# A change to a kernel

A Trainium2 kernel in raw Bass. Each change is traced through the code before it is run; then its result is given, and at the end why.

## The inputs

From the reference program:

~~~python
D_MODEL = 1024
BATCH = 1
SEQ = 256
DEPTH = 1
CHUNK = 64
Q_BLOCK = 128
EPS = 1e-6
MLA_HEADS = 8
QK_NOPE = 64
QK_ROPE = 32
QK_HEAD = QK_NOPE + QK_ROPE
V_HEAD = 64
Q_LORA = 256
KV_LORA = 128
ROPE_THETA = 10000.0
LRU_WIDTH = 1024
LRU_BLOCKS = 8
LRU_BW = LRU_WIDTH // LRU_BLOCKS
CONV_WIDTH = 4
LRU_C = 8.0
PEER_HEADS = 8
N_KEYS = 128
N_EXPERTS = N_KEYS * N_KEYS
PEER_DKEY = 256
PEER_HALF = PEER_DKEY // 2
PEER_TOPK = 16
TOKEN_BLOCK = 128
IN_COLS = Q_LORA + KV_LORA + QK_ROPE + 2 * LRU_WIDTH + 2 * D_MODEL
IN_SPLITS = [Q_LORA, Q_LORA + KV_LORA, Q_LORA + KV_LORA + QK_ROPE,
             Q_LORA + KV_LORA + QK_ROPE + LRU_WIDTH,
             Q_LORA + KV_LORA + QK_ROPE + 2 * LRU_WIDTH]
N_HEADS_ATTN = 8
HEAD_DIM = 64
ATTN_WIDTH = N_HEADS_ATTN * HEAD_DIM
MOBA_BLOCK = 256
MOBA_TOPK = 3
Q_CHUNK = 32
ROPE_THETA_2 = 500000.0
ROT_DIM = HEAD_DIM // 4
CONV_WIDTH_2 = 512
CONV_K = 3
N_BRANCH = 2
N_GROUPS = 4
EXPERTS_PER_GROUP = 8
TOPK_IN_GROUP = 2
N_MOD = 6
def setup_inputs(seed=0):
    out = dict(first_inputs(seed))
    for name, value in second_inputs(seed + 1).items():
        if name != "x":
            out[name + "_2"] = value
    return out
def setup_inputs(seed=0):
    import zlib
    import numpy as np
    out = dict(_drawn_inputs(seed))
    spreads = {}
    factors = {'norm1_g': 6.223,
     'q_a_norm_g': 8.0,
     'kv_a_norm_g': 8.0,
     'q_norm_g': 8.0,
     'k_norm_g': 8.0,
     'conv_b': 4.096,
     'b_rg': 8.0,
     'b_ig': 7.972,
     'norm2_g': 15.865,
     'g_norm1_2': 5.715,
     'g_norm2_2': 28.944,
     'g_q_2': 64.0,
     'g_k_2': 64.0,
     'conv_b_2': 64.0,
     'b_rg_2': 64.0,
     'b_re_2': 64.0}
    for name, (base, spread) in spreads.items():
        noise = np.random.default_rng([zlib.crc32(name.encode()), seed]).standard_normal(out[name].shape)
        drawn = base * np.exp(spread * noise) if base else spread * noise
        out[name] = __import__('jax').numpy.asarray(drawn.astype(out[name].dtype))
    for name, factor in factors.items():
        out[name] = (out[name] * factor).astype(out[name].dtype)
    return out
~~~

## The kernel

This version passes the check below. Parts that the changes do not touch are left out, as marked.

~~~python
import math
from contextlib import ExitStack
import numpy as np
import concourse.bass as bass
from concourse import mybir
from concourse.alu_op_type import AluOpType as ALU
F32 = mybir.dt.float32
I32 = mybir.dt.int32
U32 = mybir.dt.uint32
ACT = mybir.ActivationFunctionType
AX = mybir.AxisListType
P = 128
T = 256
TT = T // P
D = 1024
DC = D // P
# ... lines 17 to 23 left out
PH = 8
NKEY = 128
TOPK = 16
# ... lines 27 to 35 left out
NPAIR = TT * PH
KEY_OUT = -1.0e6
def columns_layout():
# ... lines 39 to 41 left out
    at, out = 0, {}
    for name, n in sizes:
        out[name] = (at, at + n)
        at += n
    return out, at
def rows_layout():
    sizes = [("q_norm_g", 96), ("k_norm_g", 96), ("g_q_2", 64), ("g_k_2", 64), ("b_rg_2", 4), ("gap", 4), ("b_re_2", 32)]
    at, out = 0, {}
    for name, n in sizes:
        out[name] = (at, at + n)
        at += n
    return out, at
def slabs_layout():
# ... lines 55 to 58 left out
    out += wide("in_mg2", "in_mg3", "ada4", "ada5", "ada6", "o_lru0", "ada8", "ada7", "ada9", "w_out1", "o_lru1", "w_out0", "ada10", "o_attn",
                "ada11", "w_query0") + [("keys", 2048)]
    out += wide("w_query1", "w_query2", "w_query3")
# ... lines 62 to 66 left out
def slab_of(a, name):
# ... lines 68 to 76 left out
    if name == "keys":
        return a["sub_keys"][0].transpose(3, 0, 1, 2).reshape(P, -1)
    if name in ("o_attn", "w_pa", "w_pb"):
        return block(a[{"o_attn": "w_o_attn", "w_pa": "w_pa_2", "w_pb": "w_pb_2"}[name]][0], 0, D)
# ... lines 81 to 84 left out
    for prefix, key, base in (("in_lx", "w_in", A0), ("in_lg", "w_in", A0 + D),
                              ("in_mg", "w_in", A0 + 2 * D), ("o_lru", "w_o_lru", 0), ("w_out", "w_out", 0),
                              ("w_query", "w_query", 0), ("in2_", "w_in_2", 0), ("w_o_2", "w_o_2", 0)):
# ... lines 88 to 91 left out
def constants():
# ... lines 93 to 115 left out
    at, where = 0, {}
    for name, a in parts:
        where[name] = (at, at + a.shape[1])
        at += a.shape[1]
    return where, np.ascontiguousarray(np.concatenate([np.asarray(a, np.float32) for _, a in parts], 1))
def attention_plan(tag, fill):
    out = [(f"{tag}qT{i}", "A" if i % 2 else "D", []) for i in range(8)]
    out.append((f"{tag}S0", "D", []))
    for h in range(HEADS):
        if h + 1 < HEADS:
            out.append((f"{tag}S{h + 1}", "D", []))
        if h < HEADS - 1:
            out += fill.get(h, [])
# ... lines 129 to 133 left out
    out += fill.get(HEADS - 1, [])
    out += [(f"{tag}O1", "D", [])] + fill.get(HEADS, []) + [(f"{tag}AT1", "A", [])] + fill.get(HEADS + 1, [])
# ... lines 136 to 146 left out
def make_plan():
    pl = [("ss1", "D", []), ("ss1r", "D", []), ("cq", "D", []), ("ckr", "D", ["in_small"]), ("lx0", "D", []), ("sscq", "D", [])]
    pl += [(f"lx{i}", "D", [f"in_lx{i // 2}"] if i % 2 else []) for i in range(1, 4)]
    pl += [(f"qp{t}{i}", "A", []) for t in range(2) for i in range(2)]
    pl += [(f"kv{t}{i}", "D", ["qkv"] if (t, i) == (1, 1) else []) for t in range(2) for i in range(2)]
    pl += [(f"lr{i}", "A", ["gates"] if i == 7 else []) for i in range(8)]
    pl += [(f"lg{i}", "A", [f"in_lg{i // 2}"] if i % 2 else []) for i in range(4)]
    pl += [(f"mg{i}", "A", [f"in_mg{i // 2}"] if i % 2 else []) for i in range(4)]
# ... lines 155 to 164 stand in the diff
    pl += [(f"zb{i}", "A", ["in2_4"] if i else []) for i in range(2)]
    pl += attention_plan("b", second_fill())
    pl += [(f"wa{i}", "D", ["w_pa"] if i == 3 else []) for i in range(4)]
    pl += [(f"wb{i}", "D", ["w_pb"] if i == 3 else []) for i in range(4)]
    pl += [("xq0", "D", []), ("xq1", "D", []), ("ss4a", "D", []), ("xr0", "D", ["w_o_20"]), ("xr1", "D", ["w_o_21"])]
    pl += [("rt0", "D", []), ("ss4b", "D", []), ("hu0", "A", []), ("hu1", "A", []), ("rt1", "D", []), ("hu2", "A", []), ("hu3", "A", [])]
    pl += [("pos", "D", []), ("cnt", "D", [])]
    return pl
# ... lines 173 to 179 stand in the diff
        if name in tail:
            banks.append(tail[name])
        elif name in split:
            banks.append(split[name])
        elif name[:3] == "acc":
            banks.append(int(name[3]))
        elif name[:2] in ("pq", "sc") and name[2:].isdigit():
            banks.append(4 + turn % 4)
            turn += 1
        else:
            banks.append(len(banks) % 8)
    before, last = [], {}
    for n, b in enumerate(banks):
        before.append(last.get(b))
        last[b] = n
    return banks, before
# ... lines 196 to 199 left out
def program(nc, g, out, ctx):
# ... lines 201 to 203 left out
    NCST = max(b for _, b in CST.values())
# ... lines 205 to 211 left out
    hT = sb("hT", [P, DC, T])
# ... lines 213 to 230 left out
    def view(at, n, pat=None, **kw):
        a = work[:, at:at + n]
# ... lines 233 to 248 left out
    ps = [ctx.enter_context(nc.psum_tensor(f"bank{i}", [P, 512], F32)) for i in range(8)]
    PLAN = make_plan()
    INDEX = {name: n for n, (name, _, _) in enumerate(PLAN)}
# ... lines 252 to 254 left out
    chunk_ready = sem("chunk_ready")
    emptied = {"A": sem("chunk_emptied_by_scalar"), "D": sem("chunk_emptied_by_vector")}
    def bank(name):
        return ps[BANK[INDEX[name]]]
    def wait_emptied(eng, name):
        n = INDEX[name]
        e = PLAN[n][1]
        eng.wait_ge(emptied[e], evacs(e, n))
    NORMS = {n: i + 1 for i, n in enumerate(("n1", "lora", "aqk", "n2a", "n2b", "n3a", "n3b", "bqk", "n4a", "n4b"))}
    H_BASE = (0, DC, 3 * DC, 5 * DC)
    def tile(t):
        return slice(t * P, (t + 1) * P)
    def cols_of(w, a, b):
        return w[:, a:b].rearrange("(c p) n -> p c n", p=P)
    def slab3(c, n):
        return lambda s: s[:, 0:c * n].rearrange("p (c n) -> p c n", n=n)
# ... lines 271 to 274 left out
    slot_of.update({"ada4": 3, "ada5": 4, "ada6": 5, "o_lru0": 3, "ada8": 0, "ada7": 4, "ada9": 5, "w_out1": 1, "o_lru1": 4, "w_out0": 0,
                    "ada10": 2, "o_attn": 5, "ada11": 2, "w_query0": 2, "keys": 3, "w_query1": NSLOT + 3, "w_query2": 0, "w_query3": 1})
# ... lines 277 to 291 left out
    for n, (name, _) in enumerate(SL):
        slab_before.append(last_in.get(SLOT[n]))
# ... lines 294 to 303 left out
    WEIGHT_SETS = [(m0, m1, m2), (m3, m4, m5), (NSLOT + 1, NSLOT, NSLOT + 3)]
    FIRST_BLOCKS, PER_ROUND, STATIC_ROUNDS = 6, 6, 5
    LAST_PAIR = NEXP // 2 - 1
    def loaded_for(kind, k):
        first, second, third = WEIGHT_SETS[kind]
        v1 = (16 if kind == 2 else loads_of_slot[first]) + 16 * k
        v3 = loads_of_slot[third] + 16 * (k if kind else k - 1)
        return [v1, loads_of_slot[second], v3]
    def static_block(b):
        if b == 2:
            return (NSLOT, NSLOT + 1, NSLOT + 3), [16, 16, loads_of_slot[NSLOT + 3]]
        slots, values = WEIGHT_SETS[b % 3], loaded_for(b % 3, b // 3)
        if b == 3:
            return (slots[0], slots[1], SPREAD), [values[0], values[1], 48]
        if b == 0:
            values = [loads_of_slot[slot] for slot in slots]
        return slots, values
    DOTTED = [f"ada{i}" for i in range(12)] + [f"bda{i}" for i in range(4, 12)]
    RING = ring_layout()
    piece_loaded = [[sem(f"ada{i}_piece{q}_loaded") for q in range(4)] for i in range(len(PIECED))]
    small_loaded = [sem(f"in_small_half{q}_loaded") for q in range(2)]
    slab_loaded = [sem(f"slab{i}_loaded") for i in range(NSLOT + 4)]
# ... lines 326 to 347 left out
    y_ready, x_ready, x_part = sem("y_ready"), sem("x_ready"), sem("x_part_ready")
# ... lines 349 to 404 left out
    sc = view(0, 4096, "p (h n) -> p h n", h=PH)
    qT = view(9240, 1024, "p (b n) -> p b n", b=2)
# ... lines 407 to 409 left out
    sc_flat = view(0, 4096)
    cand = view(6168, 256)
    hot = view(6424, 512, "p (s k j) -> p s k j", s=2, k=TOPK)
    stage = view(6936, 256)
    diag = view(7192, NROW * P, "p (k n) -> p k n", k=NROW)
    eidx = view(8216, NPAIR * TOPK, "p (b n) -> p b n", b=NPAIR).bitcast(I32)
    gsoft = view(8472, NPAIR * TOPK, "p (b n) -> p b n", b=NPAIR)
    gsum = view(8728, 2 * NPAIR, "p (b n) -> p b n", b=NPAIR)
    stop_ = view(8760, 32, "p (g k) -> p g k", g=2)
    itop = view(8792, 32, "p (g k) -> p g k", g=2).bitcast(U32)
    itopf = view(8824, 32, "p (g k) -> p g k", g=2)
    best = view(8856, 16)
    bpos = view(8872, 16).bitcast(U32)
    bhalf = view(8888, 32, "p (s n) -> p s n", s=2).bitcast(U32)
    bhalff = view(8920, 32, "p (s n) -> p s n", s=2)
    ihalf = view(8952, 32, "p (s n) -> p s n", s=2)
    dots = view(8984, 32)
# ... lines 427 to 434 stand in the diff
    top8 = view(6232, 32, "p (a t n) -> p a t n", a=2, t=TT)
    idx8 = view(6264, 32, "p (a t n) -> p a t n", a=2, t=TT).bitcast(U32)
    idxf = view(6296, 32, "p (a t n) -> p a t n", a=2, t=TT)
    gmask = view(6328, 8, "p (t n) -> p t n", t=TT)
    emask = view(6336, 64, "p (t n) -> p t n", t=TT)
    gate2v = view(6400, 16, "p (t n) -> p t n", t=TT)
    assign = view(6416, 64, "p (t n) -> p t n", t=TT)
# ... lines 442 to 465 left out
    placeT = view(2048, 512, "p (b n) -> p b n", b=2)
    y4s = view(0, 2048, "p (b n) -> p b n", b=2)
    outT = hT[:, :, :]
    hT_flat = hT[:, :, :].rearrange("p c t -> p (c t)")
    def w2_part(slot, j):
        if slot != SPREAD:
            return slot_view(slot)[:, j * D:(j + 1) * D]
# ... lines 473 to 479 stand in the diff
        sp.dma_start(crow[:, :], g["c_row"].partition_broadcast(P)).then_inc(c_in, 16)
        for n, (name, words) in enumerate(SL):
            if slab_before[n] in slab_done:
                sp.wait_ge(chunk_ready, slab_done[slab_before[n]] + 1)
            if slab_before[n] in DOTTED:
                sp.wait_ge(dots_done, DOTTED.index(slab_before[n]) + 1)
            if name == "ada1":
# ... lines 487 to 494 left out
            if name == "w_query1":
                sp.wait_ge(ring_done, 4 * len(RING))
            if name == "in2_0":
                sp.wait_ge(row_in[5], 16 * NPAIR * TOPK // NROW)
            if name == "in2_1":
                for k in range(NROW):
                    sp.wait_ge(row_in[k], 16 * NPAIR * TOPK // NROW)
            if name in late[4:6]:
                sp.wait_ge(chunk_ready, INDEX["acc3"] + 1)
            if name == "moe2_w1":
                sp.wait_ge(chunk_ready, INDEX["bS7"] + 1)
            if name == "moe2_w3":
                sp.wait_ge(chunk_ready, INDEX["xr1"] + 1)
# ... lines 508 to 540 left out
        sp.wait_ge(chunk_ready, INDEX["hu3"] + 1)
# ... lines 542 to 569 left out
    def _(pe):
        def begin(name):
            n = INDEX[name]
            if BEFORE[n] is not None:
                wait_emptied(pe, PLAN[BEFORE[n]][0])
            return ps[BANK[n]]
        def slab(name):
            n = SLAB_AT[name]
            pe.wait_ge(slab_loaded[SLOT[n]], slab_value[n])
            return slot_view(SLOT[n])
        def done(ins):
            ins.then_inc(chunk_ready, 1)
        def keep_running(name, count, moving=cst[:, 0:512]):
            n = INDEX[name]
            if BEFORE[n] is not None:
                wait_emptied(pe, PLAN[BEFORE[n]][0])
            for _ in range(count):
                nc.tensor.matmul(ps[BANK[n]][:, :], zero, moving, start=True, stop=True)
        def feature_pair(name, w, f0, rhs, nk, fresh=None):
            b = begin(name)
            for t in range(2):
                for k in range(nk):
                    if fresh is not None and t == 0:
                        pe.wait_ge(h_ready, H_BASE[fresh] + k + 1)
                    last = nc.tensor.matmul(b[:, t * T:(t + 1) * T], w[:, k, f0 + t * P:f0 + (t + 1) * P],
                                            rhs(k) if callable(rhs) else rhs[:, k, :], start=(k == 0), stop=(k == nk - 1))
            done(last)
        def turn4(name, src, ready=None):
            b = begin(name)
# ... lines 599 to 603 left out
        def sum_squares(name, n):
            b = begin(name)
# ... lines 606 to 610 left out
        def tile_features(b, w, f0, f1, rhs, nk):
            for f in range(f0, f1):
# ... lines 613 to 615 left out
        def attention(tag, hd, nth, fill):
            for i in range(8):
                t, grp = divmod(i, 4)
                b = begin(f"{tag}qT{i}")
# ... lines 620 to 624 left out
            def scores(h):
                b = begin(f"{tag}S{h}")
# ... lines 627 to 631 left out
            def weighted(grp):
                b = begin(f"{tag}O{grp}")
# ... lines 634 to 647 left out
            for h in range(HEADS):
# ... lines 649 to 654 left out
                b = begin(f"{tag}PT{h}")
# ... lines 656 to 669 left out
        b = begin("ss1")
# ... lines 671 to 677 left out
        b = begin("ss1r")
# ... lines 679 to 684 left out
        w = slab3(8, A0)(slabs[:, SLOT[SLAB_AT["in_small"]], :])
        b = begin("cq")
        for t in range(2):
            for k in range(DC):
# ... lines 689 to 692 left out
                last = nc.tensor.matmul(b[:, t * T:(t + 1) * T], w[:, k, t * P:(t + 1) * P], hT[:, k, :], start=(k == 0), stop=(k == DC - 1))
        done(last)
        b = begin("ckr")
        for k in range(DC):
            nc.tensor.matmul(b[:, 0:T], w[:, k, QC:QC + KVC], hT[:, k, :], start=(k == 0), stop=(k == DC - 1))
        wl = slab3(8, 512)(slab("in_lx0"))
        bl = begin("lx0")
        for t in range(TT):
            for k in range(DC):
                last = nc.tensor.matmul(b[:, T + t * KRC:T + (t + 1) * KRC], hT[:, k, t * P:(t + 1) * P],
# ... lines 703 to 705 left out
                last = nc.tensor.matmul(bl[:, t * T:(t + 1) * T], wl[:, k, t * P:(t + 1) * P], hT[:, k, :], start=(k == 0), stop=(k == DC - 1))
        done(last)
        b = begin("sscq")
# ... lines 709 to 712 left out
        for i in range(1, 4):
            feature_pair(f"lx{i}", slab3(8, 512)(slab(f"in_lx{i // 2}")), T * (i % 2), hT, DC)
        pe.wait_ge(lora_ready, 1)
        s = slab("qkv")
        wq = slab3(2, 768)(s)
        for t in range(TT):
            for i in range(2):
                b = begin(f"qp{t}{i}")
# ... lines 721 to 724 left out
        for t in range(TT):
            for i in range(2):
                b = begin(f"kv{t}{i}")
                done(nc.tensor.matmul(b[:, :], ckv[:, t * P:(t + 1) * P], s[:, 1536 + i * 512:2048 + i * 512],
                                      start=True, stop=True))
        s = slab("gates")
        for c in range(DC):
            b = begin(f"lr{c}")
# ... lines 733 to 737 left out
        for i in range(4):
            feature_pair(f"lg{i}", slab3(8, 512)(slab(f"in_lg{i // 2}")), T * (i % 2), hT, DC)
        for i in range(4):
            feature_pair(f"mg{i}", slab3(8, 512)(slab(f"in_mg{i // 2}")), T * (i % 2), hT, DC)
        def beside(h):
            if h < 4:
                feature_pair(f"mg{4 + h}", slab3(8, 512)(slab(f"in_mg{2 + h // 2}")), T * (h % 2), hT, DC)
            elif h < HEADS:
# ... lines 746 to 748 left out
                b = begin(f"yla{i}")
                w = slab3(8, 512)(slab(f"o_lru{i // 2}"))
                for q in range(2):
                    for k in range(DC):
                        f0 = (2 * (i % 2) + q) * P
                        last = nc.tensor.matmul(b[:, q * P:(q + 1) * P], w[:, k, f0:f0 + P], gate4[:, 0, k, :], start=(k == 0), stop=(k == DC - 1))
                done(last)
        attention("a", HD1, 0, beside)
        def recurrent(name, f0, f1):
            return tile_features(bank(name), slab3(8, 512)(slab(f"o_lru{name[3]}")), f0, f1, lambda k: gate4[:, 1, k, :], DC)
        w_attn = slab3(4, 1024)(slab("o_attn"))
        def attended(letter, t):
            for i in range(2):
                done(tile_features(begin(f"ya{letter}{i}"), w_attn, 4 * i, 4 * i + 4, lambda k: attT[:, k, tile(t)], 4))
        attended("a", 0)
        begin("ylb0")
        recurrent("ylb0", 0, 1)
        pe.wait_ge(y_ready, 1)
        def out_features(b, t, d0, d1, name="w_out"):
            for d in range(d0, d1):
                w = slab3(8, 512)(slab(f"{name}{d // 4}"))
                for k in range(DC):
                    y = yT4[t][:, k, :] if name == "w_out" else yT[k // 2][:, k % 2, tile(t)]
                    last = nc.tensor.matmul(b[:, (d % 4) * P:(d % 4 + 1) * P], w[:, k, (d % 4) * P:(d % 4 + 1) * P], y,
                                            start=(k == 0), stop=(k == DC - 1))
            return last
        def sum_tile(t, n=1):
            b = begin(f"ss{n + 1}{'ab'[t]}")
# ... lines 777 to 782 left out
        for i in range(2):
            done(out_features(begin(f"xa{i}"), 0, 4 * i, 4 * i + 4))
# ... lines 785 to 787 left out
        def query(h, a=0, z=2 * DC):
            w = slab3(8, 512)(slab(f"w_query{h // 2}"))
            b = begin(f"pq{h}") if a == 0 else bank(f"pq{h}")
            for q in range(a, z):
                p, k = divmod(q, DC)
                f0 = T * (h % 2) + p * P
                last = nc.tensor.matmul(b[:, p * T:(p + 1) * T], w[:, k, f0:f0 + P], hT[:, k, :], start=(k == 0), stop=(k == DC - 1))
            if z == 2 * DC:
                done(last)
        def key_scores(h):
            keys = slab3(16, P)(slab("keys"))
            wait_emptied(pe, f"pq{h}")
            b = begin(f"sc{h}")
            for t in range(TT):
                for p in range(2):
                    q = 2 * t + p
                    last = nc.tensor.matmul(b[:, q * P:(q + 1) * P], qT[:, h % 2, p * T + t * P:p * T + (t + 1) * P],
                                            keys[:, 2 * h + p, :], start=True, stop=True)
            done(last)
        w0 = slab3(8, 512)(slab("w_query0"))
        halves = [begin("pqa"), begin("pqb")]
        for k in range(DC):
            pe.wait_ge(h_ready, H_BASE[1] + k + 1)
            for p in range(2):
                last = nc.tensor.matmul(halves[p][:, 0:P], w0[:, k, p * P:(p + 1) * P], hT[:, k, 0:P], start=(k == 0), stop=(k == DC - 1))
                if k == DC - 1:
                    done(last)
        begin("ylb1")
        recurrent("ylb1", 0, 1)
        first_keys = slab3(16, P)(slab("keys"))
        def first_scores(name, h, q):
            b = begin(name)
            for p in range(2):
                last = nc.tensor.matmul(b[:, p * P:(p + 1) * P], q[p], first_keys[:, 2 * h + p, :], start=True, stop=True)
            done(last)
        def turn_tokens(i):
# ... lines 824 to 836 stand in the diff
        first_scores("sca", 0, [qE[:, 0, p, :] for p in range(2)])
        turn_tokens(0)
        turn_tokens(1)
        tile_query("pqd", 1, 0)
        recurrent("ylb1", 1, 3)
        wait_emptied(pe, "pqd")
        first_scores("scd", 1, [qE[:, 1, p, :] for p in range(2)])
        done(recurrent("ylb1", 3, 4))
        attended("b", 1)
        def open_sums(names):
            for name, i in names:
# ... lines 848 to 856 stand in the diff
                ins = nc.tensor.matmul(ps[2 * t + c // 4][:, (c % 4) * P:(c % 4 + 1) * P], row_at[k][:, D + c * P:D + (c + 1) * P], diag[:, k, :],
                                       start=False, stop=last_of_tile and c % 4 == 3)
                if c == 0 and n == FIRST_CLOSED + 1:
                    done(ins)
                if c == 3 and last_of_tile:
                    done(ins)
            if t == 1 and last_of_tile:
                done(ins)
            else:
                ins.then_inc(row_free[k], 1)
        FIRST_CLOSED = NPAIR * TOPK - TOPK
        for m in range(NPAIR):
            for r in range(TOPK):
                n = m * TOPK + r
# ... lines 871 to 902 stand in the diff
            for k in range(DC):
                if k == 4 and between is not None:
                    between()
                if fresh is not None:
                    pe.wait_ge(h_ready, H_BASE[fresh] + DC * t + k + 1)
                last = nc.tensor.matmul(b[:, :], hT[:, k, t * P:(t + 1) * P], w[:, k, :], start=(k == 0), stop=(k == DC - 1))
            done(last)
# ... lines 910 to 915 left out
        for n, kind in enumerate(("zx", "zb")):
            for i in range(2):
                feature_pair(f"{kind}{i}", slab3(8, 512)(slab(f"in2_{3 + n}")), T * i, hT, DC)
        def beside(h):
            if h < 2:
                feature_pair(f"zc{h}", slab3(8, 512)(slab("in2_5")), T * h, hT, DC)
            else:
                feature_pair(f"zg{h - 2}", slab3(8, 512)(slab(f"in2_{6 + (h - 2) // 2}")), T * (h % 2), hT, DC)
        attention("b", HD2, 1, beside)
        w = slab3(4, 1024)(slab("w_pa"))
# ... lines 926 to 928 left out
        w = slab3(4, 1024)(slab("w_pb"))
        for i in range(4):
            feature_pair(f"wb{i}", w, T * i, zb, 4)
        pe.wait_ge(y_ready, 3)
        for i in range(2):
            done(out_features(begin(f"xq{i}"), 0, 4 * i, 4 * i + 4, "w_o_2"))
        b = begin("xr0")
        out_features(b, 1, 0, 2, "w_o_2")
        sum_tile(0, 3)
        done(out_features(bank("xr0"), 1, 2, 4, "w_o_2"))
        done(out_features(begin("xr1"), 1, 4, 8, "w_o_2"))
        def route_tile(t):
            b = begin(f"rt{t}")
            for k in range(DC):
                pe.wait_ge(h_ready, H_BASE[3] + DC * t + k + 1)
                last = nc.tensor.matmul(b[:, 0:NROUTE], hT[:, k, tile(t)], wroute[:, k, :], start=(k == 0), stop=(k == DC - 1))
            done(last)
        def turn_routed(i):
            t, half = divmod(i, 2)
            turn4(f"hu{i}", lambda q: hT[:, 4 * half + q, tile(t)])
# ... lines 949 to 957 left out
        b = begin("pos")
        before = K("before")
# ... lines 960 to 962 left out
        b = begin("cnt")
        nc.tensor.matmul(b[:, 0:32], ones, assign[:, 0, :], start=True, stop=False)
        done(nc.tensor.matmul(b[:, 0:32], ones, assign[:, 1, :], start=False, stop=True))
        A, B, Cb, Db = ps[4], ps[5], ps[6], ps[7]
# ... lines 967 to 990 left out
        def expert_block(n1, par, slots, values, first=False, ahead=False):
            s1, s3, s2 = slots
            v1, v3, v2 = values
            ws = [slab3(8, 512)(slot_view(s1)), slab3(8, 512)(slot_view(s3))]
# ... lines 995 to 1011 left out
            if first:
                for c in range(4):
                    nc.tensor.matmul(ps[c][:, :], zero, cst[:, 0:512], start=True, stop=False)
            elif not ahead:
# ... lines 1016 to 1035 left out
        for b in range(FIRST_BLOCKS):
            slots, values = static_block(b)
            expert_block(b + 1, b % 2, slots, values, first=b == 0, ahead=b >= 4)
# ... lines 1039 to 1059 left out
    def _(act):
        A = nc.scalar.activation
        def take(name):
            act.wait_ge(chunk_ready, INDEX[name] + 1)
            return bank(name)
        def freed(ins):
            ins.then_inc(emptied["A"], 1)
# ... lines 1067 to 1077 left out
        def modulated(n, t=None):
            shift = mod[:, n // 2, 24 * (n % 2):24 * (n % 2) + DC]
            cut = slice(0, T) if t is None else tile(t)
            for c in range(DC):
                act.wait_ge(scaled_ready, H_BASE[n] + DC * (t or 0) + c + 1)
                A(hT[:, c, cut], hT[:, c, cut], ACT.Identity, bias=shift[:, c:c + 1]).then_inc(h_ready, 1)
# ... lines 1084 to 1090 left out
        def attention_rest(tag, hd, nth, fill):
            scale = hd ** -0.5
            for i in range(1, 8, 2):
                t, grp = divmod(i, 4)
                b = take(f"{tag}qT{i}")
                freed(A(qkT[0:hd, grp * 4:grp * 4 + 4, t * P:(t + 1) * P],
                        b[0:hd, :].rearrange("p (h t) -> p h t", h=4), ACT.Copy))
# ... lines 1098 to 1102 left out
            def heads_turned(grp):
                b = take(f"{tag}AT{grp}")
                freed(A(attT[:, 2 * grp:2 * grp + 2, :], b[:, :].rearrange("p (c t) -> p c t", c=2), ACT.Copy))
            soft_head(0)
            for h in range(HEADS):
# ... lines 1108 to 1111 left out
                freed(A(ptb[:, h % 4, :], take(f"{tag}PT{h}")[:, 0:3 * P], ACT.Copy))
# ... lines 1113 to 1130 left out
        for t in range(TT):
            for i in range(2):
                b = take(f"qp{t}{i}")
                freed(A(qk1[:, t, 4 * i:4 * i + 4, :], b[:, 0:384].rearrange("p (h d) -> p h d", h=4), ACT.Copy))
# ... lines 1135 to 1166 left out
        act.wait_ge(dots_done, DOTTED.index("ada11") + 1)
        A(crow[:, :], crow2, ACT.Copy).then_inc(silu_ready, 1)
        def squares_tile(t, n=1):
            for i in range(2):
                act.wait_ge(x_part, 4 * (n - 1) + 2 * t + i + 1)
                squares = sq4[:, t, 4 * i:4 * i + 4, :] if n == 1 else sqt[:, 4 * i:4 * i + 4, tile(t)]
                A(squares, xT[:, 4 * i:4 * i + 4, tile(t)], ACT.Square).then_inc(square_ready, 1)
        squares_tile(0)
# ... lines 1175 to 1181 stand in the diff
        def soft(m):
            act.wait_ge(best_ready, m + 1)
            A(gsoft[:, m, :], gsoft[:, m, :], ACT.Exp, accum_out=gsum[:, m, 0:1]).then_inc(best_exp, 1)
        for p, name in enumerate(("pqa", "pqb")):
            freed(A(qE[:, 0, p, :], take(name)[:, 0:P], ACT.Copy))
        freed(A(stage, take("sca")[:, 0:2 * NKEY], ACT.Copy))
        for i in range(2):
            freed(A(htok1[:, 0, i * 512:(i + 1) * 512], take(f"ht{i}")[:, :], ACT.Copy))
# ... lines 1190 to 1228 stand in the diff
                    root(NORMS["n3a"], P)
                if m == NPAIR - 1 and r == 10:
                    modulated(2, 0)
                act.wait_ge(dot_ready, n + 1)
                link(A(gact[:, col:col + 1], dots[:, col:col + 1], ACT.Gelu_apprx_tanh))
                link(A(wexp[:, col:col + 1], gact[:, col:col + 1], ACT.Copy, scale=gsoft[:, m, r:r + 1]))
                if n >= NROW:
                    act.wait_ge(row_free[k], n // NROW)
                A(diag[:, k, :], ident, ACT.Copy, scale=wexp[:, col:col + 1]).then_inc(diag_ready, 1)
            if 1 <= m < NPAIR - 2:
                soft(m + 2)
# ... lines 1240 to 1242 left out
        for t in range(TT):
            freed(A(qk2[:, t, 0:8, :], take(f"zq{t}")[:, :].rearrange("p (h d) -> p h d", h=8), ACT.Copy))
            freed(A(vv[:, t, :], take(f"zv{t}")[:, :], ACT.Copy))
        qk_squares("b", HD2, 1)
        for dst, kind in ((zx, "zx"), (zb, "zb")):
            for i in range(2):
                freed(A(dst[:, 2 * i:2 * i + 2, :], take(f"{kind}{i}")[:, :].rearrange("p (c t) -> p c t", c=2), ACT.Copy))
# ... lines 1250 to 1254 left out
        def tokens_out(i):
            freed(A(htok[:, i // 2, (i % 2) * 512:(i % 2 + 1) * 512], take(f"hu{i}")[:, :], ACT.Copy))
# ... lines 1257 to 1271 left out
        A(xts[:, 0, :, :, :], ps[7][:, T:2 * T].rearrange("p (c a s) -> p c a s", c=4, a=2), ACT.Copy).then_inc(xt_out, 1)
        def expert_block(n1, par):
            act.wait_ge(m_w13, n1)
            A(hps[:, :], ps[4][:, :], ACT.Copy).then_inc(hp_out, 1)
# ... lines 1276 to 1280 left out
            A(xts[:, 1 - par, :, :, :], ps[7][:, T:2 * T].rearrange("p (c a s) -> p c a s", c=4, a=2), ACT.Copy)\
                .then_inc(xt_out, 1)
            A(placeT[:, par, :], ps[7][:, 0:T], ACT.Copy).then_inc(placeT_out, 1)
            act.wait_ge(m_w2, n1 * 2 - 1)
            A(y4s[:, par, 0:512], ps[4][:, :], ACT.Copy).then_inc(y0_out, 1)
# ... lines 1286 to 1293 left out
    def _(pool):
        pool.wait_ge(chunk_ready, INDEX["lx3"] + 1)
# ... lines 1296 to 1303 left out
        for m in range(NPAIR):
            pool.wait_ge(index_ready, 1 if m == 0 else m + 2)
            for r in range(TOPK):
                n = m * TOPK + r
# ... lines 1308 to 1310 left out
                if n == 3:
                    pool.wait_ge(slab_loaded[SLOT[SLAB_AT["o_lru1"]]], slab_value[SLAB_AT["o_lru1"]])
                    pool.wait_ge(chunk_ready, INDEX["ylb1"] + 1)
                if n == 5:
                    pool.wait_ge(chunk_ready, INDEX["yab1"] + 1)
                if n == 6:
                    pool.wait_ge(slab_loaded[SLOT[SLAB_AT["o_attn"]]], slab_value[SLAB_AT["o_attn"]])
# ... lines 1318 to 1323 left out
    def _(dve):
# ... lines 1325 to 1330 left out
        def take(name):
            dve.wait_ge(chunk_ready, INDEX[name] + 1)
            return bank(name)
        def freed(name, ins):
            ins.then_inc(emptied["D"], 1)
            dve.wait_ge(emptied["D"], evacs("D", INDEX[name]))
# ... lines 1337 to 1351 left out
        def scaled(n, rstd=rst[:, 0:T], t=None):
            cut = slice(0, T) if t is None else tile(t)
            for c in range(DC):
                V.scalar_tensor_tensor(out=hT[:, c, cut], in0=xT[:, c, cut], scalar=amul[:, n, c:c + 1], in1=rstd,
# ... lines 1356 to 1358 left out
        def amuls(n, gname):
            b, k = divmod(n, 2)
            link(V.scalar_tensor_tensor(out=amul[:, n, :], in0=mod[:, b, 24 * k + 8:24 * k + 16], scalar=1.0, in1=C(gname),
                                        op0=ALU.add, op1=ALU.mult))
        def slab_dots(name, a=0, z=4):
            n = SLAB_AT[name]
            b, at = (0, 4 * int(name[3:])) if name[0] == "a" else (1, 4 * int(name[3:]))
# ... lines 1366 to 1368 left out
            for q in range(a, z):
# ... lines 1370 to 1372 left out
                ins = V.tensor_tensor_reduce(out=w, in0=w, in1=crow[:, :], scale=1.0, scalar=0.0, op0=ALU.mult, op1=ALU.add,
                                             accum_out=mod[:, b, at + q:at + q + 1])
# ... lines 1375 to 1378 left out
        def ring_dots(count):
            for _ in range(count):
                j = ring_at[0]
                ring_at[0] += 1
                at = 4 * int(RING[j // 4][3:]) + j % 4
# ... lines 1384 to 1386 left out
                V.tensor_tensor_reduce(out=w, in0=w, in1=crow2, scale=1.0, scalar=0.0, op0=ALU.mult, op1=ALU.add,
                                       accum_out=mod[:, 1, at:at + 1]).then_inc(ring_done, 1)
# ... lines 1389 to 1418 left out
        def attention(tag, hd, nth, bound, fill):
            scale = hd ** -0.5
            for i in range(0, 8, 2):
                t, grp = divmod(i, 4)
                b = take(f"{tag}qT{i}")
                freed(f"{tag}qT{i}", V.tensor_copy(qkT[0:hd, grp * 4:grp * 4 + 4, t * P:(t + 1) * P],
# ... lines 1425 to 1569 left out
        def recurrence_gate(c):
            dve.wait_ge(emptied["A"], evacs("A", INDEX[f"lr{c}"]))
# ... lines 1572 to 1630 left out
        V.nop().then_inc(y_ready, 1)
# ... lines 1632 to 1673 left out
        def route(m, part):
            n = [0 if part == 0 else 7]
            def then(ins, plain=False):
                n[0] += 1
                ins.then_inc(route_step, 1)
                dve.wait_ge(route_step, (FIRST_ROUTE + (m - 1) * ROUTE if m else 0) + n[0])
                if plain:
                    V.tensor_copy(carrier, zero[:, 0:1])
            def top16(lists):
                for half in range(2):
                    a, z = 8 * half, 8 * half + 8
                    ins = [V.max(out=v[:, a:z], in_=src) for v, x, src in lists][-1]
                    then(ins, plain=True)
                    ins = [V.max_index(out=x[:, a:z], in_max=v[:, a:z], in_values=src) for v, x, src in lists][-1]
                    then(ins, plain=half == 0)
                    if half == 0:
                        ins = [V.match_replace(out=src, in_to_replace=v[:, a:z], in_values=src, imm_value=-BIG)
                               for v, x, src in lists][-1]
                        then(ins, plain=True)
            at = (2 * PAIRS[m][1] + PAIRS[m][0]) * 256
            if part == 1:
                second_half(m, then, top16)
                assert n[0] == (ROUTE if m else FIRST_ROUTE), n[0]
                return
            then(V.tensor_copy(stage, sc_flat[:, at:at + 256]) if m else V.nop(), plain=True)
            top16([(stop_[:, q, :], itop[:, q, :], stage[:, q * NKEY:(q + 1) * NKEY]) for q in range(2)])
            V.tensor_copy(itopf[:, :, :], itop[:, :, :])
            then(V.tensor_tensor(cand.rearrange("p (a b) -> p a b", a=TOPK),
                                 stop_[:, 0, :].unsqueeze(2).to_broadcast([P, TOPK, TOPK]),
                                 stop_[:, 1, :].unsqueeze(1).to_broadcast([P, TOPK, TOPK]), ALU.add), plain=True)
            assert n[0] == 7, n[0]
        def second_half(m, then, top16):
# ... lines 1706 to 1708 left out
            def decode(a, z):
# ... lines 1710 to 1712 left out
                for q in range(2):
                    ins = V.tensor_tensor(hot[:, q, a:z, :], bhalff[:, q, a:z].unsqueeze(2).to_broadcast([P, z - a, TOPK]),
                                          K("iota32")[:, 0:TOPK].unsqueeze(1).to_broadcast([P, z - a, TOPK]), ALU.is_equal)
                then(ins)
                for q in range(2):
                    ins = V.tensor_tensor(hot[:, q, a:z, :], hot[:, q, a:z, :], itopf[:, q, :].unsqueeze(1).to_broadcast([P, z - a, TOPK]),
# ... lines 1719 to 1721 left out
                then(V.scalar_tensor_tensor(out=ihalf[:, 0, a:z], in0=ihalf[:, 0, a:z], scalar=float(NKEY), in1=ihalf[:, 1, a:z],
                                            op0=ALU.mult, op1=ALU.add))
                V.tensor_copy(eidx[:, m, a:z], ihalf[:, 0, a:z]).then_inc(index_ready, 1)
            def weigh():
                V.tensor_tensor(gsoft[:, m, :], best, best[:, 0:1].to_broadcast([P, TOPK]), ALU.subtract).then_inc(best_ready, 1)
            if m == 0:
# ... lines 1728 to 1732 left out
                decode(8, TOPK)
            else:
                top16([(best, bpos, cand)])
                weigh()
                decode(0, TOPK)
# ... lines 1738 to 1741 left out
        def row_dot(m, r):
            n = m * TOPK + r
            k, col = r % NROW, n % 32
            dve.wait_ge(row_in[k], (n // NROW + 1) * 16)
            V.tensor_tensor_reduce(out=row_at[k][:, 0:D], in0=row_at[k][:, 0:D], in1=htok1[:, PAIRS[m][0], :], scale=1.0, scalar=0.0,
                                   op0=ALU.mult, op1=ALU.add, accum_out=dots[:, col:col + 1]).then_inc(dot_ready, 1)
        wait_emptied(dve, "sca")
        route(0, 0)
        route(0, 1)
        recurrent_part(1)
        gates(0)
        attended_part("b", 1, 0)
        attended_part("b", 1, 1)
        V.nop().then_inc(y_ready, 1)
        wait_emptied(dve, "scd")
        route(1, 0)
        for m in range(NPAIR):
# ... lines 1759 to 1784 stand in the diff
                if m == NPAIR - 1 and r == 7:
                    norm_var(0, 2)
                if m == NPAIR - 1 and r == 9:
                    norm_rest(0, 2)
                row_dot(m, r)
            if m < NPAIR - 1:
                gates(m + 1)
# ... lines 1792 to 1832 left out
        V.nop().then_inc(y_ready, 1)
# ... lines 1834 to 1998 left out
~~~

## The check

Each version is built for the chip and then run in the instruction-level simulator with its race detector on. The run must end, and the outputs must be finite and agree with the reference within bounds. A version can fail by a data race, a semaphore race, a deadlock, NaN or inf, wrong values, a read of memory that it has not written, or a refusal by the build. The simulator fills memory that was never written with NaN and refuses most reads of bytes that still belong to an earlier tile. The race detector takes semaphore waits and drains, with what follows from them, as order. Queue order serves between TensorE's matmuls and transposes, except in the row-tile case below; on another engine it does not order a compute instruction's write after an earlier compute instruction's read, whatever the distance. It also counts as data races, when nothing orders them, two engines on one PSUM bank and 32-partition quadrant, reads included; two matmuls from different row tiles of one tiling mode into one bank and quadrant; and two Pool instructions in which different Q7 cores both read or both write the same 16 partitions, the cores being counted from each operand's start partition. A wait on an engine's compute instruction covers its earlier compute instructions. Most reads of SBUF or PSUM bytes last written under another tensor's name are refused, padding included.

## Change 1, to the kernel above

~~~diff
--- before.py
+++ after.py
@@ -155,10 +155,11 @@
     pl += attention_plan("a", first_fill())
     pl += [("yaa0", "D", []), ("yaa1", "D", []), ("xa0", "D", []), ("xa1", "D", []), ("ss2a", "D", []), ("ylb0", "D", ["o_lru0"])]
     pl += [("pqa", "A", []), ("pqb", "A", []), ("sca", "A", []), ("ht0", "A", []), ("ht1", "A", []), ("pqd", "A", []), ("scd", "A", [])]
-    pl += [("ylb1", "D", ["o_lru1"]), ("yab0", "D", []), ("yab1", "D", ["o_attn"]), ("xb0", "D", ["w_out0"]), ("xb1", "D", ["w_out1"])]
+    pl += [("ylb1", "D", ["o_lru1"]), ("yab0", "D", []), ("yab1", "D", ["o_attn"])]
+    pl += [("pqf", "A", []), ("scf", "A", []), ("pqg", "A", []), ("scg", "A", []), ("xb0", "D", ["w_out0"]), ("xb1", "D", ["w_out1"])]
     pl += [("ss2b", "D", []), ("pqc", "A", []), ("ht2", "A", []), ("ht3", "A", []), ("scc", "A", []), ("pqe", "A", ["w_query0"]), ("sce", "A", [])]
-    for h in range(2, PH):
-        pl += [(f"pq{h}", "A", [f"w_query{h // 2}"] if h % 2 else []), (f"sc{h}", "A", ["keys"] if h == PH - 1 else [])]
+    pl += [("pq4", "A", []), ("sc4", "A", []), ("pq5", "A", ["w_query2"]), ("sc5", "A", []), ("pq12", "A", []), ("sc12", "A", [])]
+    pl += [("pq6", "A", []), ("sc6", "A", []), ("pq13", "A", ["w_query1"]), ("sc13", "A", []), ("pq7", "A", ["w_query3"]), ("sc7", "A", ["keys"])]
     pl += [("acc0", "D", []), ("acc1", "D", []), ("ss3a", "D", []), ("acc2", "D", []), ("acc3", "D", []), ("ss3b", "D", [])]
     pl += [("zq0", "A", []), ("zk0", "D", []), ("zv0", "A", []), ("zq1", "A", ["in2_0"]), ("zk1", "D", ["in2_1"]), ("zv1", "A", ["in2_2"])]
     pl += [(f"zx{i}", "A", ["in2_3"] if i else []) for i in range(2)]
@@ -173,7 +174,7 @@
 def bank_plan(plan):
     banks, turn = [], 2
     split = {"yaa0": 4, "yaa1": 5, "xa0": 0, "xa1": 1, "ss2a": 7, "ylb0": 6, "pqa": 3, "pqb": 4, "sca": 5, "ht0": 6, "ht1": 7, "pqd": 3, "scd": 4,
-             "ylb1": 2, "yab0": 5, "yab1": 6, "xb0": 2, "xb1": 3, "ss2b": 7, "pqc": 4, "ht2": 6, "ht3": 7, "scc": 5, "pqe": 4, "sce": 5, "xq0": 0, "xq1": 1, "xr0": 2, "xr1": 3, "ss4a": 6, "ss4b": 7,
+             "ylb1": 2, "yab0": 5, "yab1": 6, "xb0": 2, "xb1": 3, "pqf": 7, "scf": 4, "pqg": 5, "scg": 6, "ss2b": 7, "pqc": 4, "ht2": 6, "ht3": 5, "scc": 7, "pqe": 4, "sce": 6, "xq0": 0, "xq1": 1, "xr0": 2, "xr1": 3, "ss4a": 6, "ss4b": 7,
              "ss3a": 4, "ss3b": 5, "zq0": 6, "zk0": 7, "zv0": 3, "zq1": 4, "zk1": 0, "zv1": 1}
     tail = {"rt0": 4, "rt1": 5, "hu0": 0, "hu1": 1, "hu2": 2, "hu3": 3, "pos": 7, "cnt": 6}
     for name, _, _ in plan:
@@ -427,8 +428,10 @@
     gact = view(9016, 32)
     wexp = view(9048, 32)
     carrier = view(9080, 1)
-    PAIRS = [(0, 0), (0, 1), (1, 0), (1, 1)] + [(m % 2, m // 2) for m in range(4, NPAIR)]
-    SCORED = ["sca", "scd", "scc", "sce"] + [f"sc{m // 2}" for m in range(4, NPAIR)]
+    PAIRS = [(0, 0), (0, 1), (0, 2), (0, 3), (1, 0), (0, 4), (1, 1), (0, 5), (1, 2), (0, 6), (1, 3), (1, 4), (1, 5), (1, 6), (0, 7), (1, 7)]
+    SCORED = ["sca", "scd", "scf", "scg", "scc", "sc4", "sce", "sc5", "sc12", "sc6", "sc13", "sc4", "sc5", "sc6", "sc7", "sc7"]
+    SINGLE = {2: ("pqf", "scf", 2, 0, 2), 9: ("pqg", "scg", 3, 0, 9), 39: ("pqe", "sce", 1, 1, 39), 82: ("pq12", "sc12", 2, 1, 82), 116: ("pq13", "sc13", 3, 1, 116)}
+    DOUBLE = [(4, 44, 2), (5, 60, 1), (6, 92, 1), (7, 130, 1)]
     row_at = [rows[:, k, :] for k in (2, 3, 1)] + [slabs[:, 4, k * 2 * D:(k + 1) * 2 * D] for k in range(2)]
     row_at += [rows[:, 0, :]] + [slabs[:, 5, k * 2 * D:(k + 1) * 2 * D] for k in range(2)]
     logit = view(6144, 80, "p (t n) -> p t n", t=TT)
@@ -473,7 +476,6 @@
         return (hT_flat[:, 0:D], hT_flat[:, D:2 * D], crow[:, :], view(9088, D))[j]
     ROUTE = 18
     FIRST_ROUTE = 24
-    QUERY_ROW = 18
     block = ctx.enter_context(nc.Block())
     @block.sync
     def _(sp):
@@ -824,13 +826,14 @@
             t, half = divmod(i, 2)
             turn4(f"ht{i}", lambda q: hT[:, 4 * half + q, t * P:(t + 1) * P])
         def tile_query(name, h, t, a=0, z=2 * DC):
+            w = slab3(8, 512)(slab(f"w_query{h // 2}"))
             b = begin(name) if a == 0 else bank(name)
             for q in range(a, z):
                 p, k = divmod(q, DC)
                 if h == 0 and p == 0:
                     pe.wait_ge(h_ready, H_BASE[1] + DC * t + k + 1)
-                f0 = T * h + p * P
-                last = nc.tensor.matmul(b[:, p * P:(p + 1) * P], w0[:, k, f0:f0 + P], hT[:, k, tile(t)], start=(k == 0), stop=(k == DC - 1))
+                f0 = T * (h % 2) + p * P
+                last = nc.tensor.matmul(b[:, p * P:(p + 1) * P], w[:, k, f0:f0 + P], hT[:, k, tile(t)], start=(k == 0), stop=(k == DC - 1))
             if z == 2 * DC:
                 done(last)
         wait_emptied(pe, "pqb")
@@ -848,9 +851,6 @@
                 wait_emptied(pe, name)
                 nc.tensor.matmul(ps[i][:, :], zero, cst[:, 0:512], start=True, stop=False)
         open_sums((("xa0", 0), ("xa1", 1)))
-        pe.wait_ge(y_ready, 2)
-        done(out_features(begin("xb0"), 1, 0, 4))
-        begin("xb1")
         def expert_row(t, k, n, last_of_tile=False):
             pe.wait_ge(diag_ready, n)
             for c in range(DC):
@@ -871,32 +871,38 @@
                 expert_row(PAIRS[m][0], r % NROW, n + 1, last_of_tile=m >= NPAIR - 2 and r == TOPK - 1)
                 if m == NPAIR - 1 and r == 4:
                     sum_tile(0, 2)
-                if n == 0:
-                    out_features(bank("xb1"), 1, 4, 6)
-                if n == 1:
-                    done(out_features(bank("xb1"), 1, 6, 8))
-                if n == 4:
+                for name, scored, h, t, first in SINGLE.values():
+                    if first <= n < first + 4:
+                        tile_query(name, h, t, 4 * (n - first), 4 * (n - first) + 4)
+                    if n == first + 6:
+                        wait_emptied(pe, name)
+                        first_scores(scored, h, [qT[:, h % 2, p * T + t * P:p * T + t * P + P] for p in range(2)])
+                if 14 <= n < 30 and n % 2 == 0:
+                    d = (n - 14) // 2
+                    if d == 0:
+                        pe.wait_ge(y_ready, 2)
+                    if d % 4 == 0:
+                        begin(f"xb{d // 4}")
+                    last = out_features(bank(f"xb{d // 4}"), 1, d, d + 1)
+                    if d % 4 == 3:
+                        done(last)
+                if n == 32:
                     sum_tile(1)
-                if n == 8:
+                if n == 36:
                     tile_query("pqc", 0, 1)
                     turn_tokens(2)
                     turn_tokens(3)
-                if n == 10:
+                if n == 38:
                     wait_emptied(pe, "pqc")
                     first_scores("scc", 0, [qT[:, 0, p * T + P:p * T + T] for p in range(2)])
-                if 11 <= n < 15:
-                    tile_query("pqe", 1, 1, 4 * n - 44, 4 * n - 40)
-                if n == 15:
+                if n == 43:
                     open_sums((("xb0", 2), ("xb1", 3)))
-                if n == 16:
-                    wait_emptied(pe, "pqe")
-                    first_scores("sce", 1, [qT[:, 1, p * T + P:p * T + T] for p in range(2)])
-                h, j = divmod(n - QUERY_ROW, 2 * TOPK)
-                h += 2
-                if 2 <= h < PH and j < 2 * DC:
-                    query(h, j, j + 1)
-                elif 2 <= h < PH and j == 2 * DC + 3:
-                    key_scores(h)
+                for h, first, each in DOUBLE:
+                    count = 2 * DC // each
+                    if first <= n < first + count:
+                        query(h, each * (n - first), each * (n - first) + each)
+                    if n == first + count + 3:
+                        key_scores(h)
         def token_tile(name, slab_name, t, fresh=None, between=None):
             w = slab3(8, 512)(slab(slab_name))
             b = begin(name)
@@ -1175,7 +1181,7 @@
         root(NORMS["n2a"], P)
         modulated(1, 0)
         def query_out(h):
-            act.wait_ge(chunk_ready, INDEX[("scc", "sce")[h - 2] if h < 4 else f"sc{h - 2}"] + 1)
+            act.wait_ge(chunk_ready, INDEX[{4: "scc", 5: "sce", 6: "sc12", 7: "sc13"}[h]] + 1)
             freed(A(qT[:, h % 2, :], take(f"pq{h}")[:, :], ACT.Copy))
         def scores_out(h):
             freed(A(sc[:, h, :], take(f"sc{h}")[:, :], ACT.Copy))
@@ -1190,39 +1196,43 @@
         freed(A(qE[:, 1, :, :], take("pqd")[:, 0:T].rearrange("p (a t) -> p a t", a=2), ACT.Copy))
         freed(A(sc_flat[:, 2 * T:3 * T], take("scd")[:, 0:2 * NKEY], ACT.Copy))
         soft(0)
-        def second_query(name, h):
-            freed(A(qT[:, h, :].rearrange("p (a t) -> p a t", a=2)[:, :, P:T], take(name)[:, 0:T].rearrange("p (a t) -> p a t", a=2), ACT.Copy))
+        def tile_query_out(name, h, t):
+            freed(A(qT[:, h % 2, :].rearrange("p (a t) -> p a t", a=2)[:, :, tile(t)], take(name)[:, 0:T].rearrange("p (a t) -> p a t", a=2), ACT.Copy))
+        def tile_scores_out(name, h, t):
+            at = (2 * h + t) * 2 * NKEY
+            freed(A(sc_flat[:, at:at + 2 * NKEY], take(name)[:, 0:2 * NKEY], ACT.Copy))
         for m in range(NPAIR):
             act.wait_ge(gate_ready, m + 1)
             for r in range(TOPK):
                 n = m * TOPK + r
                 k, col = r % NROW, n % 32
-                h, j = divmod(n - QUERY_ROW, 2 * TOPK)
-                h += 2
                 if n == 3:
                     soft(1)
-                if n == 5:
+                if n == 20:
+                    soft(2)
+                if n == 32:
                     squares_tile(1)
-                if n == 9:
+                if n == 36:
                     root(NORMS["n2b"], P)
-                if n == 10:
+                if n == 37:
                     modulated(1, 1)
-                if n == 11:
-                    second_query("pqc", 0)
+                if n == 38:
+                    tile_query_out("pqc", 0, 1)
                     for i in range(2):
                         freed(A(htok1[:, 1, i * 512:(i + 1) * 512], take(f"ht{2 + i}")[:, :], ACT.Copy))
-                if n == 13:
-                    freed(A(sc_flat[:, T:2 * T], take("scc")[:, 0:2 * NKEY], ACT.Copy))
-                if n == 16:
-                    second_query("pqe", 1)
-                if n == 18:
-                    freed(A(sc_flat[:, 3 * T:4 * T], take("sce")[:, 0:2 * NKEY], ACT.Copy))
-                if n == 20:
-                    soft(2)
-                if 2 <= h < PH and j == 2 * DC + 2:
-                    query_out(h)
-                if 2 <= h < PH and j == 2 * DC + 6:
-                    scores_out(h)
+                if n == 41:
+                    tile_scores_out("scc", 0, 1)
+                for name, scored, h, t, first in SINGLE.values():
+                    if n == first + 6:
+                        tile_query_out(name, h, t)
+                    if n == first + 9:
+                        tile_scores_out(scored, h, t)
+                for h, first, each in DOUBLE:
+                    count = 2 * DC // each
+                    if n == first + count + 2:
+                        query_out(h)
+                    if n == first + count + 6:
+                        scores_out(h)
                 if m == NPAIR - 1 and r == 3:
                     squares_tile(0, 2)
                 if m == NPAIR - 1 and r == 8:
@@ -1759,26 +1769,26 @@
             for r in range(TOPK):
                 if m == 0 and r == 2:
                     route(1, 1)
-                if m == 0 and r == 3:
+                if m == 0 and r == 15:
+                    wait_emptied(dve, "scf")
+                    route(2, 0)
+                if m == 1 and r == 8:
                     residual_tile(1, 0)
-                if m == 0 and r == 5:
+                if m == 1 and r == 15:
                     residual_tile(1, 1)
-                if m == 0 and r == 9:
+                if m == 2 and r == 4:
                     norm_var(1)
-                if m == 0 and r == 10:
+                if m == 2 and r == 5:
                     norm_rest(1)
-                if m == 0 and r == 15:
-                    wait_emptied(dve, "scc")
-                    route(2, 0)
                 if m == 1 and r == 1:
                     route(2, 1)
                 if m == 2 and r == 8:
                     mod_bias(1, 0)
                     amuls(2, "g_norm1_2")
-                if 1 <= m < NPAIR - 2 and r == (8 if m < 2 or m % 2 == 0 else 4):
+                if 1 <= m < NPAIR - 2 and r == {2: 11, 3: 12}.get(m, 8):
                     wait_emptied(dve, SCORED[m + 2])
                     route(m + 2, 0)
-                if 1 <= m < NPAIR - 2 and r == (13 if m < 2 or m % 2 == 0 else 12):
+                if 1 <= m < NPAIR - 2 and r == {2: 14, 3: 15}.get(m, 13):
                     route(m + 2, 1)
                 if m == NPAIR - 1 and r == 2:
                     experts_tile(0)
~~~

### Trace

Step 1. The diff, hunk by hunk.
- `make_plan`: adds pqf, scf, pqg, scg before xb0. Replaces the pq2..sc7 loop with pq4, sc4, pq5, sc5, pq12, sc12, pq6, sc6, pq13, sc13, pq7, sc7. This shifts most later `INDEX` and `chunk_ready` values.
- `bank_plan`: adds pqf 7, scf 4, pqg 5, scg 6. Moves ht3 to 5, scc to 7, sce to 6.
- `PAIRS`, `SCORED`: new order of (tile, head). New tables `SINGLE` and `DOUBLE` give the trip `n` at which each query in them starts. `QUERY_ROW` goes.
- `tile_query`: takes its slab by head and uses `h % 2` for the column.
- PE: xb0 and xb1 leave the head of the loop and run on even n from 14 to 28. ss2b moves to 32, pqc/ht2/ht3 to 36, scc to 38, `open_sums` to 43. Singles and doubles follow the tables.
- ACT: `query_out` waits on a new map. `tile_query_out` and `tile_scores_out` write `qT` and `sc_flat`. Evacuations are re-timed.
- DVE: `residual_tile`, `norm_var`, `norm_rest` and `route` move to other trips.

Step 2. Does `PAIRS` still cover every pair? Tile 0 lists heads 0,1,2,3,4,5,6,7 at m=0,1,2,3,5,7,9,14. Tile 1 lists 0..7 at m=4,6,8,10,11,12,13,15. All sixteen appear once, and the last two are (0,7) and (1,7), so `last_of_tile=m >= NPAIR - 2 and r == TOPK - 1` still closes tile 0 at n=239 and tile 1 at n=255.

Step 3. Does the order of PE's `done` calls match the plan? `chunk_ready` is one counter, and `take` waits for `INDEX[name] + 1`. Completions by n: pqf 5, scf 8, pqg 12, scg 15, xb0 20, xb1 28, ss2b 32, pqc, ht2, ht3 36, scc 38, pqe 42, sce 45, pq4 51 (44 + 8 trips of 2), sc4 55, pq5 75, sc5 79, pq12 85, sc12 88, pq6 107, sc6 111, pq13 119, sc13 122, pq7 145, sc7 149. This is the plan's order. However, a chunk's begin can come earlier than the previous chunk's end: xb0 begins at n=14 while scg is issued at 15, and pq4 begins at 44 while sce is issued at 45. A begin carries a wait, so the banks have to be worked out for these two.

Step 4. Banks. Named in `split`: ylb1 2, yab0 5, yab1 6, pqf 7, scf 4, pqg 5, scg 6, xb0 2, xb1 3, ss2b 7, pqc 4, ht2 6, ht3 5, scc 7, pqe 4, sce 6. Not in `split`: pq4 onward. They take `banks.append(4 + turn % 4)`, with `turn` starting at 2 (`banks, turn = [], 2`). No earlier plan entry starts with pq or sc followed by digits only, since pqa..pqg and sca..scg fail `isdigit`, so `turn` is still 2 at pq4. Result: pq4 6, sc4 7, pq5 4, sc5 5, pq12 6, sc12 7, pq6 4, sc6 5, pq13 6, sc13 7, pq7 4, sc7 5.

Step 5. xb0 begins at n=14 with scg outstanding. Bank 2's previous entry is ylb1, not scg, so `begin("xb0")` waits for an evacuation by DVE of ylb1. That lies far back in the plan and does not depend on scg. No cycle here.

Step 6. pq4 begins at n=44 with sce outstanding. Bank 6's entries in order are yab1, scg, ht2, sce, pq4. The loop `before.append(last.get(b))` gives `BEFORE[pq4]` = sce. In `query`, `b = begin(f"pq{h}") if a == 0 else bank(f"pq{h}")`; DOUBLE (4, 44, 2) calls `query(4, 0, 2)` at n=44, so a is 0 and begin runs. It executes `wait_emptied(pe, PLAN[BEFORE[n]][0])`, thus `eng.wait_ge(emptied["A"], evacs("A", INDEX["sce"]))`.

Who supplies that value? The body of `evacs` is left out, but each "A" plan entry gives one `freed` increment, and the same call is how `begin` protects every bank, so the value names the sce evacuation. ACT does it by `tile_scores_out(scored, h, t)` at n = 39 + 9 = 48, through `take("sce")`, which waits for `chunk_ready` at `INDEX["sce"] + 1`. Step 3 has that increment at n = 39 + 6 = 45, from `first_scores(scored, ...)` on PE.

PE is in order at its waits: it stands at n=44 and the instruction it waits on is emitted at n=45. Could ACT push `emptied["A"]` to the value otherwise? The next A entry in the plan after sce is pq4 itself, which PE has not finished, so its `take` blocks too. Everything before sce adds up to one less than required. ACT also comes to rest a little later, at n=45 when it needs `row_free`, or at 48 at the latest. PE waits on ACT, ACT on PE: a cycle, on every schedule.

Step 7. Is anything at n=44 able to issue sce earlier? The SINGLE loop precedes DOUBLE in the trip, but its tests at n=44 are `39 <= 44 < 43`, false, and `44 == 45`, false. Nothing else issues sce. The cycle stands.

Step 8. Does the run reach n=44? pqf (bank 7, after ht1) and scf (bank 4, after scd) rest on evacuations that ACT does before its loop. pqg and scg follow yab0 and yab1, emptied by DVE. pqc follows scf, emptied by ACT at n=11. ss2b follows pqf, emptied at 8. ht3 follows pqg, emptied at 15. scc follows ss2b, which DVE empties in `norm_var`. At n=36 PE waits for `h_ready` from ACT's `modulated(1, 1)` at 37; ACT needs only `row_free` up to row 29, which is done. The printed lines show no earlier stop.

pqf needs slab w_query1 at n=2, and the sync queue loads it only after `sp.wait_ge(ring_done, 4 * len(RING))`. Where DVE calls `ring_dots` is left out, so whether this is satisfied by n=2 is not shown.

Step 9. Remaining places. `qT` slot 0 tile 0 is written at n=8 for pqf and read by scf; pqc writes tile 1 at 38. `query_out(4)` at 54 waits for scc, and the scc reads follow scf's on PE, so both readers are covered. `sc_flat` for scf is columns 1024 to 1280, written at n=11, earlier than before; what earlier tenant lies there, such as `yT4` read until n=28, is in left-out lines. `hT` tile 0 for pqf is already covered by the waits for pqa on PE. The operands are of the same kinds as in `pqe` and `second_query`, TensorE into PSUM and ScalarE out to SBUF.

Step 10. Weighing. The bank cycle of step 6 closes from printed lines alone and occurs on every schedule: pq4 shares bank 6 with sce and is begun one row before sce is issued. A race over `sc_flat` is possible but rests on unseen layout. The forecast is a deadlock, with PE waiting at row 44 for the scalar engine to empty sce.

Verdict before the run: it deadlocks (chance of passing: 3 in 100).

### Result

The version deadlocked.

~~~text
DeadlockException: Deadlock detected!
simulate(): machine quiescent with 56 timeline(s) still parked — deadlock:
  core 0 I-10503: parked on SemWait { wait: SyncWait { sync_type: semaphore, id: 185, ant_name: Some("row5_gathered"), wait_mode: sem_ge_imm, wait_value: Some(112), wait_reg: None }, receive_overhead_ns: 7 }
  core 0 I-134: parked on SemWait { wait: SyncWait { sync_type: semaphore, id: 100, ant_name: Some("chunk_ready"), wait_mode: sem_ge_imm, wait_value: Some(109), wait_reg: None }, receive_overhead_ns: 0 }
[cut]
~~~

## Trying a fix

Step 6 found this fault. The row5_gathered wait for 112 is row 53's, whose gather needs the slot freed by row 45, beyond PE's stop at 44; chunk_ready 109 is likely a load's wait, the rest being cut. Bank 5, empty since ht3, suits sce.

~~~diff
--- before.py
+++ after.py
@@ -175,5 +175,5 @@
     banks, turn = [], 2
     split = {"yaa0": 4, "yaa1": 5, "xa0": 0, "xa1": 1, "ss2a": 7, "ylb0": 6, "pqa": 3, "pqb": 4, "sca": 5, "ht0": 6, "ht1": 7, "pqd": 3, "scd": 4,
-             "ylb1": 2, "yab0": 5, "yab1": 6, "xb0": 2, "xb1": 3, "pqf": 7, "scf": 4, "pqg": 5, "scg": 6, "ss2b": 7, "pqc": 4, "ht2": 6, "ht3": 5, "scc": 7, "pqe": 4, "sce": 6, "xq0": 0, "xq1": 1, "xr0": 2, "xr1": 3, "ss4a": 6, "ss4b": 7,
+             "ylb1": 2, "yab0": 5, "yab1": 6, "xb0": 2, "xb1": 3, "pqf": 7, "scf": 4, "pqg": 5, "scg": 6, "ss2b": 7, "pqc": 4, "ht2": 6, "ht3": 5, "scc": 7, "pqe": 4, "sce": 5, "xq0": 0, "xq1": 1, "xr0": 2, "xr1": 3, "ss4a": 6, "ss4b": 7,
              "ss3a": 4, "ss3b": 5, "zq0": 6, "zk0": 7, "zv0": 3, "zq1": 4, "zk1": 0, "zv1": 1}
     tail = {"rt0": 4, "rt1": 5, "hu0": 0, "hu1": 1, "hu2": 2, "hu3": 3, "pos": 7, "cnt": 6}
~~~

With sce in bank 5, pq4 follows ht2 in bank 6, which the scalar engine empties at trip 38, and sce follows ht3, emptied there too. The next user of bank 5 is sc5 at row 79, long after sce is emptied at 48. Later banks all follow chunks emptied in time. The remaining risk is a race in the left-out layout: scf and scg write sc_flat before the tile 1 reads of yT4 end. Chance of passing: 77 in 100.

The patched version passed the check.

The pass confirms that bank 5 for sce breaks the cycle, and the patched version keeps every re-timed trip and the rest of the change. It was not run on a chip. The race feared over `sc_flat` and `yT4`, a guess at left-out layout, did not show in the simulator. Beginning pq4 after row 45, in `DOUBLE`, is another place to mend, which no run tested.

## Why change 1 failed

The rule comes from the code: a `begin` must not wait for an evacuation whose matmuls stand later on the same queue. Before the change sce was on bank 5 and the next chunk, pq2, began at n=18, after sce was issued at 16, so no such wait arose. A chip would hang too, since the semaphore waits themselves form the cycle (not run there).

The trace in hindsight. Step 6 decided it, resting on step 4's banks and step 3's completion trips. Step 6 has one false clause: "at n=45 when it needs `row_free`". At n=45 ACT needs `row_free[5]` ≥ 5, met by rows 5, 13, 21, 29 and 37, so ACT goes on to 48. Step 8 is false in "ACT needs only `row_free` up to row 29": the printed code also makes it wait on `scaled_ready` and `dot_ready`.

Step 6 reasoned around the unseen body of `evacs`, so step 10's "closes from printed lines alone" claims too much, and step 8's emptying of ss2b in `norm_var` rests on left-out lines. The doubts about w_query1 at n=2 and about `sc_flat` are settled for the simulator: the patched version keeps both unchanged and passes.

To carry over. When chunks are re-timed and re-banked, list for each `begin` the trip at which the bank's previous chunk is issued on the same queue. If that issue comes after the `begin` on the queue, in a later trip or further down in the same one, the wait for the evacuation can never be met.
